# A change to a kernel

A Trainium2 kernel in raw Bass. Each change is traced through the code before it is run; then its result is given, and at the end why.

## The inputs

From the reference program:

~~~python
D_MODEL = 1024
BATCH = 1
SEQ = 512
DEPTH = 1
N_HEADS = 8
N_KV_GROUPS = 2
GROUP_SIZE = N_HEADS // N_KV_GROUPS
HEAD_DIM = 64
NSA_WIDTH = N_HEADS * HEAD_DIM
KV_WIDTH = N_KV_GROUPS * HEAD_DIM
CMP_STRIDE = 16
CMP_BLOCK = 2 * CMP_STRIDE
CMP_HIDDEN = 256
SEL_BLOCK = 64
SEL_PER_CMP = SEL_BLOCK // CMP_STRIDE
N_SELECT = 16
WINDOW = 512
Q_BLOCK = 128
LRU_WIDTH = 512
LRU_BLOCKS = 8
LRU_BLOCK_DIM = LRU_WIDTH // LRU_BLOCKS
CONV_WIDTH = 4
LRU_C = 8.0
N_BUCKETS = 32
MAX_DISTANCE = 128
N_BRANCHES = 2
EPS = 1e-6
NEG = -1e30
FORCE_SCORE = 1e9
IN_SIZES = (NSA_WIDTH, 6 * KV_WIDTH, NSA_WIDTH, 3 * N_HEADS, LRU_WIDTH, LRU_WIDTH, N_BRANCHES * D_MODEL)
D_IN = NSA_WIDTH + 6 * KV_WIDTH + NSA_WIDTH + 3 * N_HEADS + LRU_WIDTH + LRU_WIDTH + N_BRANCHES * D_MODEL
M_HEADS = 4
M_HEAD_DIM = 128
M_WIDTH = M_HEADS * M_HEAD_DIM
CHUNK = 64
D_HEADS = 4
D_HEAD_DIM = 64
D_V_DIM = 2 * D_HEAD_DIM
D_WIDTH = D_HEADS * D_V_DIM
ROPE_THETA = 500000.0
ROPE_DIM = D_HEAD_DIM // 4
def setup_inputs(seed=0):
    out = dict(first_inputs(seed))
    for name, value in second_inputs(seed + 1).items():
        if name != "x":
            out[name + "_2"] = value
    return out
def setup_inputs(seed=0):
    import zlib
    import numpy as np
    out = dict(_drawn_inputs(seed))
    spreads = {}
    factors = {'q_norm_gain': 7.312,
     'k_norm_gain': 5.484,
     'cmp_b1': 7.085,
     'lru_ba': 8.0,
     'lru_bx': 8.0,
     'norm1_w_2': 6.824,
     'b_igate_2': 64.0,
     'conv_b_2': 57.942,
     'mlstm_norm_w_2': 5.03,
     'q_norm_w_2': 8.0,
     'k_norm_w_2': 8.0,
     'lam_q1_2': 64.0,
     'lam_k1_2': 64.0,
     'lam_q2_2': 8.0,
     'lam_k2_2': 8.0,
     'subln_w_2': 4.897,
     'norm2_w_2': 2.866,
     'b_rg_2': 6.79,
     'b_re_2': 5.318}
    for name, (base, spread) in spreads.items():
        noise = np.random.default_rng([zlib.crc32(name.encode()), seed]).standard_normal(out[name].shape)
        drawn = base * np.exp(spread * noise) if base else spread * noise
        out[name] = __import__('jax').numpy.asarray(drawn.astype(out[name].dtype))
    for name, factor in factors.items():
        out[name] = (out[name] * factor).astype(out[name].dtype)
    return out
~~~

## The kernel

This version passes the check below. Parts that the changes do not touch are left out, as marked.

~~~python
import numpy as np
import concourse.bass as bass
from concourse import mybir
F32 = mybir.dt.float32
I32 = mybir.dt.int32
U32 = mybir.dt.uint32
ALU = mybir.AluOpType
ACT = mybir.ActivationFunctionType
AX = mybir.AxisListType
S, D = 512, 1024
NT = 4
NEG = -1e30
# ... lines 13 to 60 left out
    def __init__(self, sem, step=1):
        self.sem, self.step, self.n, self.values = sem, step, 0, {}
    def up(self, *name):
        self.n += self.step
        self.values[name] = self.n
        return self.sem, self.step
    def at(self, *name):
        return self.sem, self.values.get(name, 0)
# ... lines 69 to 71 left out
        self.free, self.filled = (free, n), (full, 1)
        self.full, self.read, self.out = (full, n + 1), (free, 1), (free, n + 1)
# ... lines 74 to 80 left out
    def take(self, lo, hi, *name):
        i = self.turn.get((lo, hi), lo)
        self.turn[lo, hi] = lo + (i + 1 - lo) % (hi - lo)
        u = self.uses[name] = Use(self.aps[i], self.fulls[i], self.frees[i], self.n[i])
        self.n[i] += 1
        return u
    def use(self, *name):
        return self.uses.get(name) or Use(self.aps[0], self.fulls[0], self.frees[0], 0)
# ... lines 89 to 91 left out
    def wait_ge(self, sem, value):
        if self.seen.get(str(sem), 0) < value:
            self.e.wait_ge(sem, value)
            self.seen[str(sem)] = value
# ... lines 96 to 98 left out
    def take(self, *a, **k):
        return self
# ... lines 101 to 106 left out
def fv(ap, dims):
    return bass.AP(ap.tensor, ap.offset, [list(ap.ap[0])] + [list(d) for d in dims])
def r128(ap):
    return ap.rearrange("(r c) -> r c", c=128)
def build(nc, A, out, CD, COFF, CSMALL):
    counts = []
    def sig(*names, step=1):
        made = [Count(nc.alloc_semaphore(n), step) for n in names]
        counts.extend(made)
        return made if len(made) > 1 else made[0]
# ... lines 117 to 119 left out
    X = sbuf("X", NT * D)
    HT = sbuf("HT", 8 * S)
    COLA, COLB = sbuf("COLA", 128), sbuf("COLB", 128)
    GBC = sbuf("GBC", 2048)
    SM = sbuf("SM", 2720)
    WIQ = sbuf("W0", 4160)
    W = [WIQ[:, 0:4096]] + [sbuf(f"W{i}", 4096) for i in range(1, 4)]
    AR = 22552
    AN = sbuf("AN", AR)
    B = Banks([nc.alloc_psum_tensor(f"PS{i}", [128, 512], F32).ap() for i in range(8)],
              [nc.alloc_semaphore(f"bank{i}_full") for i in range(8)],
              [nc.alloc_semaphore(f"bank{i}_free") for i in range(8)])
# ... lines 132 to 140 left out
    xs = X.rearrange("p (i d) -> p i d", i=NT)
    hT = HT.rearrange("p (c t) -> p c t", c=8)
    ident, ones = k("ident"), k("ones")
    eps, one = k("eps"), k("one")
    def tile(i):
        return slice(i * 128, (i + 1) * 128)
    def wv(slot, kc, nw):
        return W[slot][:, 0:kc * nw].rearrange("p (c n) -> p c n", c=kc)
    def wsrc(w, n0, nw):
        return w.rearrange("(c p) n -> p c n", p=128)[:, :, n0:n0 + nw]
    def cols(tile, items):
        place, n = {}, 0
# ... lines 153 to 158 left out
    cb, nB = cols(COLB, [("n1", 8), ("n2", 8), ("conv_w", 32), ("conv_b", 8), ("subln", 1), ("mn", 4), ("bada", 48)])
# ... lines 160 to 175 left out
    KN, RD, SH, SIN, COS = (small(32) for _ in range(5))
# ... lines 177 to 182 left out
    HS2, HR2, HS3, HR3 = (small(32) for _ in range(4))
    COLI, COLM = (small(16).rearrange("p (j h) -> p j h", j=4) for _ in range(2))
    IFT = small(32).rearrange("p (i n) -> p i n", i=4)
    DEN, DM, DRS, SUB = small(4), small(64), small(16), small(1)
# ... lines 187 to 192 stand in the diff
        nonlocal o
        a = AN[:, o:o + n]
        o += n
# ... lines 196 to 200 left out
    PB = [area(512) for _ in range(4)]
# ... lines 202 to 238 left out
    w1in, w2in = A["w_in"], A["w_in_2"][0]
    xn2 = AN[:, 0:4096].rearrange("p (i d) -> p i d", i=NT)
    o = 0
    QM = area(2048).rearrange("p (c t) -> p c t", c=4)
    KM = area(2048).rearrange("p (c t) -> p c t", c=4)
    VA = area(4 * 516).rearrange("p (i h d) -> p i h d", i=4, h=4)
    OM = area(2048).rearrange("p (i d) -> p i d", i=4)
    QDR = area(2048).rearrange("p (i d) -> p i d", i=4)
    KDR = area(2048).rearrange("p (i d) -> p i d", i=4)
    VD = area(2048).rearrange("p (i d) -> p i d", i=4)
# ... lines 249 to 251 left out
    PB2 = [area(512) for _ in range(4)]
    PT2 = [area(512) for _ in range(2)]
    CV = [area(516) for _ in range(2)]
# ... lines 255 to 259 left out
    RA = [PB2[3], PT2[0], PT2[1], CV[0]]
    CI = CV[1][0:4, 0:512]
    SQ2 = VD.rearrange("p i d -> p (i d)")
# ... lines 263 to 269 stand in the diff
    SB = [kdr[:, 0:1280], omf[:, 0:1280]]
# ... lines 271 to 279 stand in the diff
    offs = [0, 512, 896, 1152]
    msc = 128.0 ** -0.5
    o = 0
# ... lines 283 to 288 left out
    O1, O2 = (area(128).rearrange("p (i n) -> p i n", i=4) for _ in range(2))
# ... lines 290 to 315 left out
    W0, W1 = small(4), small(4)
# ... lines 317 to 319 left out
    flagi = small(1).bitcast(I32)
    COL, ROW, WHOLE, NONE_ = (small(8) for _ in range(4))
    x_in = sig(*[f"x{i}_in" for i in range(NT)], step=16)
# ... lines 323 to 328 stand in the diff
    exp_in = sig(*[f"expert{i}_in" for i in range(NE)], step=16)
    mod_out, mod_back = sig("mod_out", "mod_back", step=16)
    part_in = sig("ada_half0_in", "ada_half1_in", step=16)
    b1_in = sig("b1_in", step=16)
    stage_in = sig(*[f"stage{i}_in" for i in range(4)], step=16)
    xg_in = sig(*[f"xg{i}_in" for i in range(4)], step=16)
    yo_out = sig(*[f"yo{i}_out" for i in range(2)], step=16)
    ones_set, norm_act, norm_dve = sig("ones_set", "norm_act", "norm_dve")
    hn_act, hn_dve, conv_dve, cmp_act, cmp_dve = sig("hn_act", "hn_dve", "conv_dve", "cmp_act", "cmp_dve")
    spl_act, spl_dve, rope_act, rope_dve = sig("spl_act", "spl_dve", "rope_act", "rope_dve")
    lru_act, lru_dve, gate_act = sig("lru_act", "lru_dve", "gate_act")
# ... lines 340 to 343 left out
    res_dve, on_act, on_dve = sig("res_dve", "on_act", "on_dve")
    if_act, if_dve = sig("if_act", "if_dve")
    rot_act, rot_dve = sig("rot_act", "rot_dve")
    qk_dve, qk_act, set_dve = sig("qk_dve", "qk_act", "set_dve")
    mw_dve, mw_act, den_act, den_dve, hm_act = sig("mw_dve", "mw_act", "den_act", "den_dve", "hm_act")
    dmax_dve, dexp_act, diff_dve, hd_act = sig("dmax_dve", "dexp_act", "diff_dve", "hd_act")
    om_act, om_dve = sig("om_act", "om_dve")
    rt_act, rt_dve = sig("rt_act", "rt_dve")
    moe_act, more_dve = sig("moe_act", "more_dve")
    def sp_x(sp, ws):
        for i in range(NT):
            sp.dma_start(xs[:, i, :], A["x"][0, tile(i), :]).then_inc(*x_in[i].up())
# ... lines 356 to 398 left out
    def pe_norm(pe, wp):
# ... lines 400 to 403 left out
        for i in range(NT):
            for q in range(2):
                u = B.take(0, 8, "xT", i, q)
                wp.wait_ge(*u.free)
                wp.wait_ge(*norm_dve.at("xn", i))
# ... lines 409 to 411 left out
    def act_norm(act, wa):
        for i in range(NT):
            wa.wait_ge(*x_in[i].at())
            act.activation(xn1[:, i, :], xs[:, i, :], ACT.Square, accum_out=SS[:, i:i + 1]).then_inc(*norm_act.up("sum", i))
            wa.wait_ge(*norm_act.at("sum", i))
            wa.wait_ge(*consts_in.at())
            act.activation(RS[:, i:i + 1], SS[:, i:i + 1], ACT.Sqrt, bias=eps, scale=1.0 / D).then_inc(*norm_act.up("root", i))
# ... lines 419 to 434 left out
            dve.tensor_scalar(xn1[:, i, :], xs[:, i, :], RS[:, i:i + 1], None, ALU.mult).then_inc(*norm_dve.up("xn", i))
# ... lines 436 to 587 left out
    def dve_conv(dve, wd, ms):
        cw, cbias = ca["conv_w"], ca["conv_b"]
# ... lines 590 to 709 left out
        dve.tensor_reduce(CS[0:31, :], CQ[0:31, :].rearrange("p (g d) -> p g d", g=2), AX.X, ALU.add).then_inc(*cmp_dve.up("sum"))
# ... lines 711 to 756 left out
        def step(n, ins):
            ins.then_inc(*spl_dve.up(n))
            wd.wait_ge(*spl_dve.at(n))
# ... lines 760 to 883 left out
        for step in range(STEPS):
# ... lines 885 to 1009 left out
            dve.tensor_reduce(CSM, scv, AX.X, ALU.add).then_inc(*sel_dve.up("sum", i))
# ... lines 1011 to 1031 left out
        for step in range(STEPS):
# ... lines 1033 to 1058 left out
        for step in range(NU + 2):
# ... lines 1060 to 1108 left out
        for step in range(STEPS):
# ... lines 1110 to 1168 left out
        for half in range(2):
# ... lines 1170 to 1192 left out
        for step in range(3, 32):
# ... lines 1194 to 1200 left out
        half, mh = divmod(m, 4)
# ... lines 1202 to 1230 left out
        for step in range(32):
# ... lines 1232 to 1244 left out
    def dve_merge1(dve, wd):
        for step in range(32):
# ... lines 1247 to 1267 left out
        for kx, nm in ((1, "n1"), (3, "n2")):
# ... lines 1269 to 1271 left out
            dve.tensor_tensor(MODC[:, kx, :], MODC[:, kx, :], cb[nm], ALU.mult).then_inc(*mod_dve.up("scale", kx))
# ... lines 1273 to 1281 left out
    def pe_turn_x(pe, wp, name, xn, i):
        for q in range(2):
            u = B.take(0, 8, name, i, q)
            wp.wait_ge(*u.free)
            wp.wait_ge(*on_dve.at(name, "xn", i))
# ... lines 1287 to 1289 left out
    def act_out(act, wa, name, xn, i, summed):
        wa.wait_ge(*summed)
        act.activation(xn[:, i, :], xs[:, i, :], ACT.Square, accum_out=SS[:, i:i + 1]).then_inc(*on_act.up(name, "sum", i))
        wa.wait_ge(*on_act.at(name, "sum", i))
        act.activation(RS[:, i:i + 1], SS[:, i:i + 1], ACT.Sqrt, bias=eps, scale=1.0 / D).then_inc(*on_act.up(name, "root", i))
# ... lines 1295 to 1303 left out
    def dve_norm_x(dve, wd, name, xn, i):
        wd.wait_ge(*on_act.at(name, "root", i))
        dve.reciprocal(RS[:, i:i + 1], RS[:, i:i + 1]).then_inc(*on_dve.up(name, "rs", i))
        wd.wait_ge(*on_dve.at(name, "rs", i))
        dve.tensor_scalar(xn[:, i, :], xs[:, i, :], RS[:, i:i + 1], None, ALU.mult).then_inc(*on_dve.up(name, "xn", i))
# ... lines 1309 to 1323 left out
    def act_out1(act, wa):
        for i in range(NT):
            if i == 0:
                wa.wait_ge(*B.use("pb", 7).full)
# ... lines 1328 to 1332 left out
    def dve_out1(dve, wd):
        for i in range(NT):
            for n in range(2):
                u = B.use("wo", i, n)
                xv = xs[:, i, n * 512:(n + 1) * 512]
                wd.wait_ge(*u.full)
                dve.tensor_tensor(xv, xv, u.ap, ALU.add).then_inc(*u.read)
            dve_norm_x(dve, wd, "xT2", xn2, i)
            if i:
                dve_turn_x(dve, wd, "xT2", 0, i - 1)
        dve_turn_x(dve, wd, "xT2", 0, 3)
    def wait_hT2(w, i):
        w.wait_ge(*B.use("xT2", i, 0).out)
        w.wait_ge(*B.use("xT2", i, 1).out)
# ... lines 1347 to 1363 stand in the diff
        wp.wait_ge(*ring[slot].at(name))
        wait_hT2(wp, i)
        for c in range(8):
            t = pe.matmul(u.ap, hT[:, c, tile(i)], wv(slot, 8, 512)[:, c, :], start=c == 0, stop=c == 7)
        t.then_inc(*u.filled)
    def pe_qd(pe, wp, i):
        u = [B.take(0, 8, "qd", i, n) for n in range(2)]
        wp.wait_ge(*u[0].free)
        wp.wait_ge(*u[1].free)
        wp.wait_ge(*ring[0].at("qd"))
# ... lines 1374 to 1380 left out
    def act_qd(act, wa, i):
        u = B.use("qd", i, 0)
        wa.wait_ge(*u.full)
        act.activation(IFT[:, i, :], u.ap[:, 0:8], ACT.Copy)
        act.activation(QDR[:, i, 0:252], u.ap[:, 8:260], ACT.Copy).then_inc(*u.read)
        u = B.use("qd", i, 1)
        wa.wait_ge(*u.full)
        act.activation(QDR[:, i, 252:512], u.ap[:, 0:260], ACT.Copy).then_inc(*u.read)
    def pe_block2(pe, wp):
# ... lines 1390 to 1396 stand in the diff
            wp.wait_ge(*B.use("qd", 3, 0).out)
# ... lines 1398 to 1415 stand in the diff
        wp.wait_ge(*if_act.at("em"))
        for j in range(4):
            pe.transpose(u.ap[:, 4 * j:4 * j + 4], CI[:, tile(j)], ident[0:4, 0:4])
            t = pe.transpose(u.ap[:, 16 + 4 * j:20 + 4 * j], EM[:, tile(j)], ident[0:4, 0:4])
        t.then_inc(*u.filled)
        for n, src in enumerate((QDR, KDR)):
            for h in range(4):
                u = B.take(0, 8, "dT", n, h)
                wp.wait_ge(*u.free)
                wp.wait_ge(*rot_dve.at("r2", n))
# ... lines 1426 to 1440 stand in the diff
        act.activation(IG, u.ap[0:4, :], ACT.Identity, bias=BIF[0:4, 0:1]).then_inc(*u.read)
        wa.wait_ge(*mt_dve.at("m", 7))
# ... lines 1443 to 1446 left out
        act.activation(TB_, TA, ACT.Abs).then_inc(*if_act.up("abs"))
        wa.wait_ge(*if_act.at("abs"))
# ... lines 1449 to 1473 stand in the diff
                wa.wait_ge(*u.full)
                wa.wait_ge(*rot_dve.at("r2", 1))
                act.activation(dst[:, h, :], u.ap, ACT.Copy, scale=0.125 if n == 0 else 1.0).then_inc(*u.read)
# ... lines 1477 to 1494 stand in the diff
        dve.tensor_tensor(sv, sv, fv(HR2, [[1, 32], [0, 64]]), ALU.mult).then_inc(*rot_dve.up("n", n))
        wd.wait_ge(*rot_dve.at("n", n))
        dve.tensor_tensor(sv, sv, fv(QKW[:, 64 * n:64 * n + 1], [[0, 32], [1, 64]]), ALU.mult).then_inc(*rot_dve.up("w", n))
        wd.wait_ge(*rot_dve.at("w", n))
        for x, (a, b) in enumerate(((r1, cosb), (r2, sinb), (r2, cosb), (r1, sinb))):
            dve.tensor_tensor(RT[x], a, b, ALU.mult).then_inc(*rot_dve.up("t", n, x))
        wd.wait_ge(*rot_dve.at("t", n, 3))
        dve.tensor_tensor(r1, RT[0], RT[1], ALU.subtract)
        dve.tensor_tensor(r2, RT[2], RT[3], ALU.add).then_inc(*rot_dve.up("r2", n))
    def dve_gates2(dve, wd):
        dve.memset(ONE4, 1.0).then_inc(*set_dve.up("one"))
# ... lines 1506 to 1508 left out
        dve.tensor_tensor(LF, TA, TB_, ALU.subtract).then_inc(*if_dve.up("lf"))
        wd.wait_ge(*if_dve.at("lf"))
        dve.tensor_tensor_scan(MR, LF, IG, 0.0, ALU.add, ALU.max).then_inc(*if_dve.up("mr"))
        wd.wait_ge(*set_dve.at("one"))
        for j in range(4):
            cs = slice(128 * j, 512)
            if j:
                wd.wait_ge(*if_dve.at("ra", j - 1))
            dve.tensor_tensor_scan(CUM[:, cs], ONE4[:, cs], LF[:, cs], 0.0, ALU.mult, ALU.add).then_inc(*if_dve.up("cum", j))
# ... lines 1518 to 1541 stand in the diff
        dve.tensor_copy(COLM.rearrange("p j h -> p (j h)"), u.ap[:, 16:32]).then_inc(*u.read)
    def pe_mlstm(pe, wp):
        for h in range(5):
            if h < 4:
                for j in range(4):
# ... lines 1547 to 1549 left out
                    pe.matmul(u.ap[:, 0:n], fv(ident[0:4, h:h + 1], [[0, 128]]), RA[j][0:4, 128 * j:512],
# ... lines 1551 to 1553 left out
                    wp.wait_ge(*qk_act.at(7))
                    pe.matmul(u.ap[:, 0:n], KM[:, h, tile(j)], QM[:, h, 128 * j:512], start=True, stop=True).then_inc(*u.filled)
                pe_tokens2(pe, wp, "vd", 2, h, 7, 8)
            if h:
# ... lines 1558 to 1564 stand in the diff
                        o0 = offs[j] + (i - j) * 128
                        t = pe.matmul(u.ap[:, 0:129], SB[(h - 1) % 2][:, o0:o0 + 128], VA[:, j, h - 1, :], start=j == 0, stop=j == i)
                    t.then_inc(*u.filled)
    def act_mlstm(act, wa):
        for h in range(5):
            if h < 4:
# ... lines 1571 to 1582 left out
                act.activation(VD[:, h, :], u.ap, ACT.Copy).then_inc(*u.read)
            if h:
                for i in range(NT):
                    u = B.use("mv", h - 1, i)
                    if h > 1:
                        wa.wait_ge(*B.use("mv", h - 2, i).out)
# ... lines 1589 to 1597 left out
    def dve_mlstm(dve, wd):
        for h in range(5):
            if h < 4:
                for j in range(4):
# ... lines 1602 to 1606 left out
                    if h > 1:
                        wd.wait_ge(*B.use("mv", h - 2, 3).full)
# ... lines 1609 to 1624 left out
    def pe_om(pe, wp, step):
        if step < 8:
# ... lines 1627 to 1629 left out
            wp.wait_ge(*ring[3].at("om"))
# ... lines 1631 to 1637 left out
    def pe_turn_h(pe, wp, name, src, i, ready, lo=7, hi=8):
# ... lines 1639 to 1644 left out
    def act_om(act, wa, step):
# ... lines 1646 to 1648 left out
        if step < 8 and step % 2:
            u = B.use("om", step // 2)
            if step == 1:
                wa.wait_ge(*B.use("mv", 3, 3).full)
            wa.wait_ge(*u.full)
            act.activation(OM[:, step // 2, :], u.ap, ACT.Copy).then_inc(*u.read)
        if step == 8:
            wa.wait_ge(*B.use("om", 3).out)
            act.activation(omf, omf, ACT.Sigmoid).then_inc(*om_act.up("om"))
    def dve_om(dve, wd, step):
        if step == 0:
            wd.wait_ge(*om_act.at("root"))
            dve.reciprocal(HR3[:, 0:16], HR3[:, 0:16]).then_inc(*om_dve.up("r"))
        if 9 <= step < 13:
            i = step - 9
            wd.wait_ge(*om_dve.at("r"))
            wd.wait_ge(*om_act.at("om"))
# ... lines 1666 to 1669 left out
            t.then_inc(*om_dve.up("gated", i))
# ... lines 1671 to 1682 left out
        for step in range(ND + 3):
# ... lines 1684 to 1710 left out
    def act_diff(act, wa):
        for step in range(ND + 3):
            act_om(act, wa, step)
            u = step - 2
            if 0 <= u < ND and u % 2:
# ... lines 1716 to 1719 left out
                act.activation(PT2[1][:, 0:n], b.ap[:, 0:n], ACT.Copy).then_inc(*b.read)
# ... lines 1721 to 1739 left out
    def dve_difference(dve, wd, u):
# ... lines 1741 to 1743 left out
        s0, s1 = DM[:, c8 + 2:c8 + 3], DM[:, c8 + 6:c8 + 7]
        p = PB2[u % 4][:, 0:n]
        wd.wait_ge(*B.use("dqk", u, 1).out)
        dve.reciprocal(s1, s1).then_inc(*diff_dve.up("r1", u))
        wd.wait_ge(*diff_dve.at("r1", u))
        dve.scalar_tensor_tensor(out=s1, in0=s1, scalar=NLAM, in1=s0, op0=ALU.mult, op1=ALU.mult).then_inc(*diff_dve.up("s1", u))
        wd.wait_ge(*diff_dve.at("s1", u))
        dve.scalar_tensor_tensor(out=p, in0=SB2[u % 2][:, 0:n], scalar=s1, in1=p, op0=ALU.mult, op1=ALU.add).then_inc(*diff_dve.up("p", u))
        dve.reciprocal(DRS[:, 4 * i + h:4 * i + h + 1], s0).then_inc(*diff_dve.up("r0", u))
    def dve_diff(dve, wd):
        for step in range(ND + 3):
# ... lines 1755 to 1764 left out
            if step < ND:
                i, h = DUNITS[step]
                n = (i + 1) * 128
                for m in range(2):
# ... lines 1769 to 1774 left out
                    if i:
                        dve.tensor_reduce(m2, b.ap[:, 0:n - 128], AX.X, ALU.max).then_inc(*dmax_dve.up("far", step, m))
# ... lines 1777 to 1782 left out
            if 0 <= u < ND and DUNITS[u][1] == 3:
                i = DUNITS[u][0]
                b = B.use("dacc", i)
                if i == 0:
                    wd.wait_ge(*B.use("dT", 1, 3).full)
                    wd.wait_ge(*B.use("mqk", 3, 3).out)
                    dve.tensor_scalar(SUB, cb["subln"], 1.0 - LAM0, None, ALU.mult).then_inc(*set_dve.up("sub"))
                wd.wait_ge(*diff_dve.at("r0", 4 * i + 3))
                wd.wait_ge(*b.full)
# ... lines 1792 to 1800 stand in the diff
                ws.wait_ge(*B.use(("vd", "om")[part], 3).full)
            else:
                ws.wait_ge(*B.use("prod", part - 2, 1, 4).full)
            w = W[2 + part % 2].rearrange("p (g c n) -> p g c n", g=2, c=8)
            for n, g0 in enumerate((3592, 4616)):
# ... lines 1806 to 1811 stand in the diff
        w = W[2 + g % 2].rearrange("p (g c n) -> p g c n", g=2, c=8)[:, n]
        return [w[:, 4 * b:4 * b + 4, 128 * a:128 * a + 128] for a in range(2) for b in range(2)]
    def gate_to(g, n):
        return [by_tile(PB2[x]) if n else MT2[:, 2 * g + x] for x in range(2)]
    def by_tile(a):
        return a.rearrange("p (i t) -> p i t", t=128)
    def pool_halves(pool, wg):
# ... lines 1819 to 1833 stand in the diff
                s1, s2, s4 = WS[n]
                wg.wait_ge(*ring[2 + g % 2].at("g2", g))
                if g:
# ... lines 1837 to 1841 left out
                step((g, n, 1), pool.tensor_tensor(s1, a21, a22, ALU.add))
                step((g, n, 2), pool.tensor_tensor(s2, s1, a11, ALU.subtract))
                step((g, n, 3), pool.tensor_tensor(a21, a11, a21, ALU.subtract))
                step((g, n, 4), pool.tensor_tensor(s4, a12, s2, ALU.subtract))
    def pe_gate_pair(pe, wp, g, n):
        a11, a12, a21, a22 = gate_w(g, n)
# ... lines 1848 to 1854 stand in the diff
            wp.wait_ge(*u.free)
            if x == 6:
                wp.wait_ge(*win_pool.at(g, n, 4))
# ... lines 1858 to 1860 left out
    def act_gate_pair(act, wa, g, n):
# ... lines 1862 to 1868 left out
        act.activation(P1C[n], u.ap[:, 0:256], ACT.Copy).then_inc(*u.read)
# ... lines 1870 to 1875 left out
    def dve_gate_first(dve, wd, g, n):
# ... lines 1877 to 1884 left out
        dve.tensor_tensor(U4[n], u.ap[:, 0:256], U2[n], ALU.add).then_inc(*win_dve.up(g, n, "U4"))
    def dve_gate_pair(dve, wd, g, n):
# ... lines 1887 to 1899 left out
        wd.wait_ge(*win_dve.at(g, n, "U4"))
        wd.wait_ge(*u.full)
        dve.tensor_tensor(g0[:, 2:4], by_tile(u.ap[:, 0:256]), by_tile(U4[n]), ALU.add).then_inc(*u.read)
# ... lines 1903 to 1924 left out
    def act_merge2(act, wa):
        wa.wait_ge(*hd_act.at(3, 3))
        act.activation(HR3[:, 16:32], HS3[:, 16:32], ACT.Sqrt, bias=eps, scale=1.0 / 128).then_inc(*om_act.up("root2"))
        wa.wait_ge(*set_dve.at("sub"))
# ... lines 1929 to 1936 left out
    def dve_merge2(dve, wd):
        wd.wait_ge(*om_act.at("root2"))
        dve.reciprocal(HR3[:, 16:32], HR3[:, 16:32]).then_inc(*om_dve.up("r2"))
        wd.wait_ge(*om_dve.at("r2"))
        for i in range(NT):
            v = HD[:, i, :].rearrange("p (h d) -> p h d", d=128)
            dve.tensor_tensor(v, v, fv(HR3[:, 16 + 4 * i:17 + 4 * i], [[1, 4], [0, 128]]), ALU.mult).then_inc(*om_dve.up("hd", i))
        wd.wait_ge(*B.use("dqk", ND - 1, 1).full)
        def gated(g, n):
# ... lines 1946 to 2015 left out
                pool.tensor_tensor(PRE[i], PRE[i - 1], O1[:, i - 1, :], ALU.add).then_inc(*pre_pool.up(i, "half"))
# ... lines 2017 to 2070 left out
    def act_evict_x3(act, wa, i):
# ... lines 2072 to 2075 left out
        act.activation(XT3[1][:, i % 2].rearrange("p c t -> p (c t)"), u.ap, ACT.Copy).then_inc(*u.read)
    def act_square(act, wa, i, n):
        wa.wait_ge(*res_dve.at(i, n))
        act.activation(XN[:, i, 512 * n:512 * n + 512], xs[:, i, 512 * n:512 * n + 512], ACT.Square,
                       accum_out=SS2[:, 2 * i + n:2 * i + n + 1]).then_inc(*on_act.up("sq3", i, n))
    def act_out2(act, wa):
        for i in range(NT):
            act_square(act, wa, i, 0)
        for i in range(NT):
            act_evict_x3(act, wa, i)
            act_square(act, wa, i, 1)
            wa.wait_ge(*on_act.at("sq3", i, 1))
            wa.wait_ge(*on_dve.at("half", i))
            act.activation(RS[:, i:i + 1], SS2[:, 2 * i + 1:2 * i + 2], ACT.Sqrt, bias=BS[:, i:i + 1],
                           scale=1.0 / D).then_inc(*on_act.up("root3", i))
            wa.wait_ge(*on_dve.at("rs3", i))
            act.activation(XN[:, i, :], xs[:, i, :], ACT.Copy, scale=RS[:, i:i + 1]).then_inc(*on_act.up("xn3", i))
            wa.wait_ge(*on_act.at("xn3", i))
# ... lines 2094 to 2099 stand in the diff
        if n:
            wd.wait_ge(*res_dve.at(3, 0))
            if i:
                wd.wait_ge(*res_dve.at(i - 1, 1))
        elif i:
# ... lines 2105 to 2112 left out
    def dve_root(dve, wd, i):
        wd.wait_ge(*on_act.at("root3", i))
        dve.reciprocal(RS[:, i:i + 1], RS[:, i:i + 1]).then_inc(*on_dve.up("rs3", i))
    def dve_half_sum(dve, wd, i):
        wd.wait_ge(*on_act.at("sq3", i, 0))
        dve.tensor_scalar(BS[:, i:i + 1], SS2[:, 2 * i:2 * i + 1], 1.0 / D, EPS, ALU.mult, ALU.add).then_inc(*on_dve.up("half", i))
    le = LG[:, :, 4:36]
    def dve_choose(dve, wd, i):
        def then(n, ins):
            ins.then_inc(*rt_dve.up(n, i))
# ... lines 2123 to 2125 left out
        wd.wait_ge(*on_dve.at("rs3", i))
# ... lines 2127 to 2183 left out
    def dve_route(dve, wd):
        def then(n, ins):
            ins.then_inc(*rt_dve.up(n))
# ... lines 2187 to 2189 left out
        dve.tensor_scalar(TID[:, 0:NP], u.ap[:, 0:NP], float(S), None, ALU.add).then_inc(*u.read)
# ... lines 2191 to 2193 left out
        then("s1", dve.tensor_reduce(G2, LX, AX.X, ALU.add))
# ... lines 2195 to 2201 left out
            then(("cw", n), dve.tensor_tensor(CW[n], oh, fv(w, [[1, 4], [0, 32]]), ALU.mult))
    def dve_counts(dve, wd):
        def then(n, ins):
            ins.then_inc(*rt_dve.up(n))
# ... lines 2206 to 2236 left out
    def wait_place(w, m, half=1):
# ... lines 2238 to 2257 left out
    def sp_expert(sp, ws, m, halves=(0, 1)):
# ... lines 2259 to 2467 left out
    def dve_further(dve, wd):
        def then(n, ins):
            ins.then_inc(*more_dve.up(n))
# ... lines 2471 to 2502 left out
        dve.tensor_scalar(TID[:, NP:NTILE], u.ap[:, 0:NOV], float(S), None, ALU.add).then_inc(*u.read)
# ... lines 2504 to 2518 left out
        ws = Waits(sp)
# ... lines 2520 to 2532 left out
    def pool_program(pool):
        wg = Waits(pool)
        pool_loads(pool, wg)
        pool_line(pool, wg)
# ... lines 2537 to 2542 stand in the diff
        pool_tiles(pool, wg, 0, NP)
        wg.wait_ge(*rt_dve.at("flag"))
# ... lines 2545 to 2554 left out
        wp = Waits(pe)
# ... lines 2556 to 2586 left out
        wa = Waits(act)
# ... lines 2588 to 2619 left out
        wd = Waits(dve)
# ... lines 2621 to 2667 left out
def program(nc, shapes):
    table, off, n = constants()
    A = {}
    for name in NAMES:
        shape, dt = shapes[name]
        A[name] = nc.dram_tensor(f"in_{name}", shape, dt, kind="ExternalInput").ap()
# ... lines 2674 to 2689 left out
~~~

## The check

Each version is built for the chip and then run in the instruction-level simulator with its race detector on. The run must end, and the outputs must be finite and agree with the reference within bounds. A version can fail by a data race, a semaphore race, a deadlock, NaN or inf, wrong values, a read of memory that it has not written, or a refusal by the build. The simulator fills memory that was never written with NaN and refuses most reads of bytes that still belong to an earlier tile.

## Change 1, to the kernel above

~~~diff
--- before.py
+++ after.py
@@ -187,6 +187,7 @@
     MODC = small(32).rearrange("p (k c) -> p k c", k=4)
     scr = nc.dram_tensor("scr_line", [8, 2, 1024], F32).ap()
     xnd = nc.dram_tensor("scr_xn", [S, D], F32).ap()
+    xd = nc.dram_tensor("scr_x", [S, D], F32).ap()
     modd = nc.dram_tensor("scr_mod", [2, D], F32).ap()
     o = 0
     def area(n):
@@ -263,7 +264,7 @@
     RT = [AN[:, QKDo + 2048 + 256 * n:QKDo + 2048 + 256 * (n + 1)].rearrange("p (i h f) -> p i h f", i=4, h=8)
           for n in range(4)]
     omf = OM.rearrange("p i d -> p (i d)")
-    CB = [omf[:, 516 * n:516 * n + 516] for n in range(2)]
+    CB = [omf[:, 0:1030], WIQ[:, 3072:4102]]
     HM, HD = QDR, KDR
     kdr = KDR.rearrange("p i d -> p (i d)")
     WB = [kdr[:, 1280:1792], PB2[0]]
@@ -271,9 +272,8 @@
     SB2 = [CV[0][:, 0:512], CV[1][:, 0:512]]
     HMT, HDT = QM, KM
     half_t = [hT[:, 4 * a:4 * a + 4, 256 * b:256 * b + 256] for a in range(2) for b in range(2)]
-    TS = [omf[:, 1024 * n:1024 * n + 1024].rearrange("p (c t) -> p c t", c=4) for n in range(2)]
-    TS.append(half_t[1])
-    TS.append(fv(VA[:, 0, 1, 0:1], [[516, 4], [1, 256]]))
+    TS = [X[:, 1024 * n:1024 * n + 1024].rearrange("p (c t) -> p c t", c=4) for n in range(4)]
+    WH = [[W[s][:, 1024 * x:1024 * x + 1024].rearrange("p (c f) -> p c f", c=4) for x in range(3)] for s in range(2)]
     WS = [[AN[:, QKDo + 5120 + 1536 * n + 512 * x:QKDo + 5632 + 1536 * n + 512 * x].rearrange("p (c f) -> p c f", c=4)
            for x in range(3)] for n in range(2)]
     P1C, U2, U3, U4 = ([SQ2[:, 1024 * n + 256 * x:1024 * n + 256 * x + 256] for n in range(2)] for x in range(4))
@@ -323,6 +323,8 @@
     consts_in, gain_in, line_in, rows_in, w2c_in, small_in, bd_in, bars_in, wr_in = sig(
         "consts_in", "gain_in", "line_in", "rows_in", "w2c_in", "small_in", "bd_in", "bars_in", "wr_in", step=16)
     line_out, line_back, xn_out = sig("line_out", "line_back", "xn_out", step=16)
+    x_spilled = sig(*[f"x{i}_spilled" for i in range(NT)], step=16)
+    x_back = sig(*[f"x{i}_back" for i in range(NT)], step=16)
     x_out = sig("x_half0_out", "x_half1_out", step=16)
     ring = sig(*[f"ring{i}_in" for i in range(4)], step=16)
     last_in = sig("last_chunks0_in", "last_chunks4_in", step=16)
@@ -1347,17 +1349,128 @@
     def sp_block2(sp, ws):
         ws.wait_ge(*B.use("pa", 7).full)
         sp.dma_start(WIQ.rearrange("p (c n) -> p c n", c=8), wsrc(w2in, 2048, 520)).then_inc(*ring[0].up("qd"))
+        for i in range(NT - 1):
+            sp_spill(sp, ws, i)
         ws.wait_ge(*B.use("wo", 3, 0).full)
         sp.dma_start(wv(2, 8, 512), wsrc(w2in, 2568, 512)).then_inc(*ring[2].up("kd"))
         ws.wait_ge(*B.use("wo", 3, 1).full)
-        sp.dma_start(wv(3, 8, 512), wsrc(w2in, 0, 512)).then_inc(*ring[3].up("cm", 0))
-        ws.wait_ge(*B.use("qd", 3, 1).full)
-        sp.dma_start(wv(0, 8, 512), wsrc(w2in, 512, 512)).then_inc(*ring[0].up("cm", 1))
+        sp.dma_start(wv(3, 8, 512), wsrc(w2in, 0, 512)).then_inc(*ring[3].up("cm0"))
+        sp_spill(sp, ws, NT - 1)
+        ws.wait_ge(*B.use("kd", 4).full)
+        sp.dma_start(wv(2, 8, 512), wsrc(w2in, 512, 512)).then_inc(*ring[2].up("cm1"))
         sp.dma_start(wv(1, 8, 512), wsrc(w2in, 1024, 512)).then_inc(*ring[1].up("va"))
-        ws.wait_ge(*B.use("kd", 3).full)
+        ws.wait_ge(*B.use("cm0", 4).full)
+        sp.dma_start(wv(3, 8, 512), wsrc(w2in, 1536, 512)).then_inc(*ring[3].up("om"))
+        ws.wait_ge(*B.use("cm1", 4).full)
         sp.dma_start(wv(2, 8, 512), wsrc(w2in, 3080, 512)).then_inc(*ring[2].up("vd"))
-        ws.wait_ge(*B.use("cm", 3).full)
-        sp.dma_start(wv(3, 8, 512), wsrc(w2in, 1536, 512)).then_inc(*ring[3].up("om"))
+    def sp_spill(sp, ws, i):
+        ws.wait_ge(*B.use("wo", i, 0).out)
+        ws.wait_ge(*B.use("wo", i, 1).out)
+        sp.dma_start(xd[tile(i), :], xs[:, i, :]).then_inc(*x_spilled[i].up())
+    win2_pool, win2_dve = sig("halves_pool", "halves_dve")
+    HALVES = (("kd", 2, 1, True), ("cm0", 3, 0, False), ("cm1", 2, 0, False), ("va", 1, 0, True))
+    slot_of = {name: (slot, ws_) for name, slot, ws_, _ in HALVES}
+    def half_w(slot):
+        w = wv(slot, 8, 512)
+        return [w[:, 4 * b:4 * b + 4, 256 * a:256 * a + 256] for a in range(2) for b in range(2)]
+    def half_dst(name):
+        if name == "kd":
+            return [KDR[:, 2 * j:2 * j + 2, 256 * a:256 * a + 256] for a in range(2) for j in range(2)]
+        if name == "va":
+            return [VA[:, 2 * j:2 * j + 2, 2 * a:2 * a + 2, 0:128] for a in range(2) for j in range(2)]
+        return [fv(CB[a][:, 3 + 256 * j:4 + 256 * j], [[515, 2], [1, 256]]) for a in range(2) for j in range(2)]
+    def half_src(u, name):
+        if name == "va":
+            return u.ap.rearrange("p (t h d) -> p t h d", t=2, h=2)
+        return u.ap.rearrange("p (t d) -> p t d", t=2)
+    def wait_halves(w, name):
+        for x in (2, 3, 5, 4):
+            w.wait_ge(*B.use(name, x).out)
+    def pool_block2(pool, wg):
+        def step(n, ins):
+            ins.then_inc(*win2_pool.up(*n))
+            wg.wait_ge(*win2_pool.at(*n))
+        b11, b12, b21, b22 = half_t
+        wait_hT2(wg, 3)
+        for i, (a, b) in enumerate(((b12, b11), (b22, TS[0]), (b22, b12), (b21, TS[1]))):
+            wg.wait_ge(*x_spilled[i].at())
+            wg.wait_ge(*on_act.at("xT2", "sum", i))
+            wg.wait_ge(*on_dve.at("xT2", "xn", i))
+            step(("T", i + 1), pool.tensor_tensor(TS[i], a, b, ALU.subtract))
+        earlier = None
+        for name, slot, place, _ in HALVES:
+            a11, a12, a21, a22 = half_w(slot)
+            s1, s2, s4 = WH[place]
+            wg.wait_ge(*ring[slot].at(name))
+            if name == "kd":
+                wg.wait_ge(*B.use("pb", 7).full)
+            elif name == "cm0":
+                wg.wait_ge(*B.use("qd", 3, 1).full)
+            else:
+                wg.wait_ge(*B.use(earlier, 6).full)
+                wg.wait_ge(*B.use(earlier, 5).full)
+            step((name, 1), pool.tensor_tensor(s1, a21, a22, ALU.add))
+            step((name, 2), pool.tensor_tensor(s2, s1, a11, ALU.subtract))
+            if name in ("cm1", "va"):
+                wg.wait_ge(*B.use(earlier, 3).full)
+            step((name, 4), pool.tensor_tensor(s4, a12, s2, ALU.subtract))
+            step((name, 3), pool.tensor_tensor(a21, a11, a21, ALU.subtract))
+            earlier = name
+    def pe_half(pe, wp, name, x):
+        _, slot, place, tokens = [h for h in HALVES if h[0] == name][0]
+        a11, a12, a21, a22 = half_w(slot)
+        b11, b12, b21, b22 = half_t
+        s1, s2, s4 = WH[place]
+        s, t = {1: (a11, b11), 6: (s2, TS[1]), 2: (a12, b21), 5: (s1, TS[0]), 3: (s4, b22), 7: (a21, TS[2]),
+                4: (a22, TS[3])}[x]
+        u = B.take(0, 8, name, x)
+        wp.wait_ge(*u.free)
+        wp.wait_ge(*ring[slot].at(name))
+        wait_hT2(wp, 3)
+        if x in (6, 5, 7, 4):
+            wp.wait_ge(*win2_pool.at("T", {5: 1, 6: 2, 7: 3, 4: 4}[x]))
+        if x in (6, 5, 3, 7):
+            wp.wait_ge(*win2_pool.at(name, {6: 2, 5: 1, 3: 4, 7: 3}[x]))
+        for half in range(2):
+            r = slice(128 * half, 128 * half + 128)
+            for c in range(4):
+                if tokens:
+                    m = pe.matmul(u.ap[:, 256 * half:256 * half + 256], t[:, c, r], s[:, c, :], start=c == 0, stop=c == 3)
+                else:
+                    m = pe.matmul(u.ap[:, 256 * half:256 * half + 256], s[:, c, r], t[:, c, :], start=c == 0, stop=c == 3)
+        m.then_inc(*u.filled)
+    def act_half(act, wa, name):
+        u = B.use(name, 1)
+        wa.wait_ge(*u.full)
+        act.activation(half_dst(name)[0], half_src(u, name), ACT.Copy).then_inc(*u.read)
+    def dve_half(dve, wd, name, x):
+        c11, c12, c21, c22 = half_dst(name)
+        u = B.use(name, x)
+        v = half_src(u, name)
+        wd.wait_ge(*u.full)
+        if x == 6:
+            wd.wait_ge(*B.use(name, 1).out)
+            if name == "cm1":
+                wd.wait_ge(*qk_dve.at(3, 3))
+            dve.tensor_tensor(c21, v, c11, ALU.add).then_inc(*u.read)
+        if x == 2:
+            wd.wait_ge(*B.use(name, 6).out)
+            dve.tensor_tensor(c11, v, c11, ALU.add).then_inc(*u.read)
+        if x == 5:
+            wd.wait_ge(*B.use(name, 6).out)
+            dve.tensor_tensor(c12, v, c21, ALU.add).then_inc(*win2_dve.up(name, "U4"))
+        if x == 3:
+            wd.wait_ge(*win2_dve.at(name, "U4"))
+            dve.tensor_tensor(c12, v, c12, ALU.add).then_inc(*u.read)
+        if x == 7:
+            wd.wait_ge(*win2_dve.at(name, "U4"))
+            dve.tensor_tensor(c21, v, c21, ALU.add).then_inc(*u.read)
+            wd.wait_ge(*u.out)
+            u = B.use(name, 5)
+            dve.tensor_tensor(c22, half_src(u, name), c21, ALU.add).then_inc(*u.read)
+        if x == 4:
+            wd.wait_ge(*B.use(name, 5).out)
+            dve.tensor_tensor(c21, v, c21, ALU.add).then_inc(*u.read)
     def pe_tokens2(pe, wp, name, slot, i, lo=0, hi=8):
         u = B.take(lo, hi, name, i)
         wp.wait_ge(*u.free)
@@ -1390,7 +1503,7 @@
         pe_qd(pe, wp, 1)
         pe_qd(pe, wp, 2)
         pe_qd(pe, wp, 3)
-        pe_tokens2(pe, wp, "kd", 2, 0)
+        pe_half(pe, wp, "kd", 1)
         for n, name in enumerate(("i", "f")):
             u = B.take(0, 8, name)
             wp.wait_ge(*u.free)
@@ -1398,18 +1511,11 @@
             for i in range(NT):
                 t = pe.transpose(u.ap[0:4, tile(i)], IFT[:, i, 4 * n:4 * n + 4], ident)
             t.then_inc(*u.filled)
-        for i in range(1, NT):
-            pe_tokens2(pe, wp, "kd", 2, i)
-        for mm_ in range(8):
-            u = B.take(0, 8, "cm", mm_)
-            slot = (3, 0)[mm_ // 4]
-            wp.wait_ge(*u.free)
-            wp.wait_ge(*ring[slot].at("cm", mm_ // 4))
-            for c in range(8):
-                t = pe.matmul(u.ap, wv(slot, 8, 512)[:, c, tile(mm_ % 4)], hT[:, c, :], start=c == 0, stop=c == 7)
-            t.then_inc(*u.filled)
-        for i in range(NT):
-            pe_tokens2(pe, wp, "va", 1, i)
+        for x in (6, 2, 5, 3, 7, 4):
+            pe_half(pe, wp, "kd", x)
+        for name in ("cm0", "cm1", "va"):
+            for x in (1, 6, 2, 5, 3, 7, 4):
+                pe_half(pe, wp, name, x)
         u = B.take(0, 8, "ci")
         wp.wait_ge(*u.free)
         wp.wait_ge(*if_dve.at("ra", 3))
@@ -1426,15 +1532,15 @@
                 for i in range(NT):
                     t = pe.transpose(u.ap[:, tile(i)], src[:, i, tile(h)], ident)
                 t.then_inc(*u.filled)
-    def act_kd(act, wa, i):
-        u = B.use("kd", i)
-        wa.wait_ge(*u.full)
-        act.activation(KDR[:, i, :], u.ap, ACT.Copy).then_inc(*u.read)
+    def act_silu2(act, wa, mm_):
+        v = (QM, KM)[mm_ // 4][:, mm_ % 4, :]
+        wa.wait_ge(*qk_dve.at(mm_, 3))
+        act.activation(v, v, ACT.Silu).then_inc(*qk_act.up(mm_))
     def act_block2(act, wa):
         act_qd(act, wa, 1)
         act_qd(act, wa, 2)
         act_qd(act, wa, 3)
-        act_kd(act, wa, 0)
+        act_half(act, wa, "kd")
         u = B.use("i")
         wa.wait_ge(*u.full)
         wa.wait_ge(*small_in.at())
@@ -1449,25 +1555,22 @@
         act.activation(TB_, TB_, ACT.Exp, scale=-1.0).then_inc(*if_act.up("exp"))
         wa.wait_ge(*if_act.at("exp"))
         act.activation(TB_, TB_, ACT.Ln, bias=one[0:4]).then_inc(*if_act.up("ln"))
+        act_rotate(act, wa, 0)
         wa.wait_ge(*if_dve.at("ra", 3))
         act.activation(EM, MR, ACT.Exp, scale=-1.0).then_inc(*if_act.up("em"))
-        for i in range(1, NT):
-            act_kd(act, wa, i)
-        for mm_ in range(8):
-            u = B.use("cm", mm_)
-            dst = (QM, KM)[mm_ // 4]
-            wa.wait_ge(*u.full)
-            if mm_ > 1:
-                wa.wait_ge(*qk_dve.at(mm_ - 2, 3))
-            act.activation(CB[mm_ % 2][:, 3:515], u.ap, ACT.Copy).then_inc(*u.read)
-            wa.wait_ge(*qk_dve.at(mm_, 3))
-            act.activation(dst[:, mm_ % 4, :], dst[:, mm_ % 4, :], ACT.Silu).then_inc(*qk_act.up(mm_))
-            if mm_ % 4 == 3:
-                act_rotate(act, wa, mm_ // 4)
-        for i in range(NT):
-            u = B.use("va", i)
-            wa.wait_ge(*u.full)
-            act.activation(VA[:, i, :, 0:128], u.ap.rearrange("p (h d) -> p h d", h=4), ACT.Copy).then_inc(*u.read)
+        act_root(act, wa, 0)
+        act_rotate(act, wa, 1)
+        act_half(act, wa, "cm0")
+        act_root(act, wa, 1)
+        act_silu2(act, wa, 0)
+        act_silu2(act, wa, 1)
+        wa.wait_ge(*qk_dve.at(1, 3))
+        act_half(act, wa, "cm1")
+        for mm_ in range(2, 6):
+            act_silu2(act, wa, mm_)
+        act_half(act, wa, "va")
+        act_silu2(act, wa, 6)
+        act_silu2(act, wa, 7)
         for n, dst in enumerate((QDT, KDT)):
             for h in range(4):
                 u = B.use("dT", n, h)
@@ -1477,18 +1580,22 @@
     def act_rotate(act, wa, n):
         if n:
             wa.wait_ge(*rot_dve.at("sum", 0))
-        wa.wait_ge(*(B.use("kd", 3).out if n else B.use("qd", 3, 1).out))
+            wait_halves(wa, "kd")
+        else:
+            wa.wait_ge(*B.use("qd", 3, 1).out)
         act.activation(SQ2, (QDR, KDR)[n].rearrange("p i d -> p (i d)"), ACT.Square).then_inc(*rot_act.up("sq", n))
+    def act_root(act, wa, n):
         wa.wait_ge(*rot_dve.at("sum", n))
         act.activation(HR2, HS2, ACT.Sqrt, bias=eps, scale=1.0 / 64).then_inc(*rot_act.up("root", n))
+    def dve_rotate_sum(dve, wd, n):
+        wd.wait_ge(*rot_act.at("sq", n))
+        dve.tensor_reduce(HS2, SQ2.rearrange("p (n d) -> p n d", d=64), AX.X, ALU.add).then_inc(*rot_dve.up("sum", n))
     def dve_rotate(dve, wd, n):
         src = (QDR, KDR)[n]
         sv = src.rearrange("p i (h d) -> p (i h) d", d=64)
         s4 = src.rearrange("p i (h d) -> p i h d", d=64)
         r1, r2 = s4[:, :, :, 0:8], s4[:, :, :, 8:16]
         cosb, sinb = fv(COS, [[8, 4], [0, 8], [1, 8]]), fv(SIN, [[8, 4], [0, 8], [1, 8]])
-        wd.wait_ge(*rot_act.at("sq", n))
-        dve.tensor_reduce(HS2, SQ2.rearrange("p (n d) -> p n d", d=64), AX.X, ALU.add).then_inc(*rot_dve.up("sum", n))
         wd.wait_ge(*rot_act.at("root", n))
         dve.reciprocal(HR2, HR2).then_inc(*rot_dve.up("r", n))
         wd.wait_ge(*rot_dve.at("r", n))
@@ -1518,24 +1625,53 @@
             wd.wait_ge(*if_dve.at("cum", j))
             dve.tensor_tensor(CI[:, tile(j)], IG[:, tile(j)], CUM[:, tile(j)], ALU.subtract).then_inc(*if_dve.up("ci", j))
             dve.tensor_tensor(RA[j][0:4, cs], CUM[:, cs], MR[:, cs], ALU.subtract).then_inc(*if_dve.up("ra", j))
+    def dve_conv2(dve, wd, mm_):
+        cw, cbias = cb["conv_w"], cb["conv_b"]
+        a, dst = mm_ % 4 // 2, (QM, KM)[mm_ // 4][:, mm_ % 4, :]
+        c = CB[a][:, 515 * (mm_ % 2):515 * (mm_ % 2) + 515]
+        name = ("cm0", "cm1")[mm_ // 4]
+        wd.wait_ge(*B.use(name, (3, 4)[a]).out)
+        wd.wait_ge(*B.use(name, (2, 5)[a]).out)
+        wd.wait_ge(*set_dve.at("zero", a, mm_ % 2))
+        dve.tensor_scalar(dst, c[:, 3:515], cw[:, 24 + mm_:25 + mm_], cbias[:, mm_:mm_ + 1],
+                          ALU.mult, ALU.add).then_inc(*qk_dve.up(mm_, 0))
+        for j in range(3):
+            wd.wait_ge(*qk_dve.at(mm_, j))
+            dve.scalar_tensor_tensor(out=dst, in0=c[:, j:j + 512], scalar=cw[:, 8 * j + mm_:8 * j + mm_ + 1],
+                                     in1=dst, op0=ALU.mult, op1=ALU.add).then_inc(*qk_dve.up(mm_, j + 1))
     def dve_block2(dve, wd):
+        dve.memset(VA[:, :, :, 128:129], 1.0).then_inc(*set_dve.up("va"))
+        for a in range(2):
+            if a:
+                wd.wait_ge(*B.use("qd", 3, 1).full)
+            for n in range(2):
+                dve.memset(CB[a][:, 515 * n:515 * n + 3], 0.0).then_inc(*set_dve.up("zero", a, n))
+        dve_half(dve, wd, "kd", 6)
         dve_gates2(dve, wd)
-        for n in range(2):
-            dve.memset(CB[n][:, 0:3], 0.0).then_inc(*set_dve.up("zero", n))
-        dve.memset(VA[:, :, :, 128:129], 1.0).then_inc(*set_dve.up("va"))
-        wd.wait_ge(*set_dve.at("zero", 1))
-        cw, cbias = cb["conv_w"], cb["conv_b"]
-        for mm_ in range(8):
-            c, dst = CB[mm_ % 2], (QM, KM)[mm_ // 4][:, mm_ % 4, :]
-            wd.wait_ge(*B.use("cm", mm_).out)
-            dve.tensor_scalar(dst, c[:, 3:515], cw[:, 24 + mm_:25 + mm_], cbias[:, mm_:mm_ + 1],
-                              ALU.mult, ALU.add).then_inc(*qk_dve.up(mm_, 0))
-            for j in range(3):
-                wd.wait_ge(*qk_dve.at(mm_, j))
-                dve.scalar_tensor_tensor(out=dst, in0=c[:, j:j + 512], scalar=cw[:, 8 * j + mm_:8 * j + mm_ + 1],
-                                         in1=dst, op0=ALU.mult, op1=ALU.add).then_inc(*qk_dve.up(mm_, j + 1))
-            if mm_ % 4 == 3:
-                dve_rotate(dve, wd, mm_ // 4)
+        for x in (2, 5, 3):
+            dve_half(dve, wd, "kd", x)
+        dve_rotate_sum(dve, wd, 0)
+        dve_half(dve, wd, "kd", 7)
+        dve_rotate(dve, wd, 0)
+        dve_half(dve, wd, "kd", 4)
+        dve_rotate_sum(dve, wd, 1)
+        dve_half(dve, wd, "cm0", 6)
+        dve_half(dve, wd, "cm0", 2)
+        dve_rotate(dve, wd, 1)
+        for g, name in enumerate(("cm0", "cm1")):
+            if g:
+                dve_half(dve, wd, name, 6)
+                dve_half(dve, wd, name, 2)
+            dve_half(dve, wd, name, 5)
+            dve_half(dve, wd, name, 3)
+            dve_conv2(dve, wd, 4 * g)
+            dve_conv2(dve, wd, 4 * g + 1)
+            dve_half(dve, wd, name, 7)
+            dve_half(dve, wd, name, 4)
+            dve_conv2(dve, wd, 4 * g + 2)
+            dve_conv2(dve, wd, 4 * g + 3)
+        for x in (6, 2, 5, 3, 7, 4):
+            dve_half(dve, wd, "va", x)
         u = B.use("ci")
         wd.wait_ge(*u.full)
         dve.tensor_copy(COLI.rearrange("p j h -> p (j h)"), u.ap[:, 0:16])
@@ -1558,7 +1694,7 @@
                 for i in range(NT):
                     u = B.take(5, 7, "mv", h - 1, i)
                     wp.wait_ge(*u.free)
-                    wp.wait_ge(*B.use("va", 3).out)
+                    wait_halves(wp, "va")
                     wp.wait_ge(*set_dve.at("va"))
                     for j in range(i + 1):
                         wp.wait_ge(*B.use("mqk", h - 1, j).out)
@@ -1792,9 +1928,9 @@
                 dve.tensor_tensor(HD[:, i, :].rearrange("p (h d) -> p h d", d=128), b.ap.rearrange("p (h d) -> p h d", d=128),
                                   fv(DRS[:, 4 * i:4 * i + 1], [[1, 4], [0, 128]]), ALU.mult).then_inc(*b.read)
     def sp_merge2(sp, ws):
-        ws.wait_ge(*B.use("cm", 7).full)
+        ws.wait_ge(*B.use("va", 4).full)
+        ws.wait_ge(*qk_dve.at(7, 3))
         sp.dma_start(wv(0, 4, 1024), wsrc(A["w_br_m_2"][0], 0, 1024)).then_inc(*ring[0].up("pm"))
-        ws.wait_ge(*B.use("va", 3).full)
         sp.dma_start(wv(1, 4, 1024), wsrc(A["w_br_d_2"][0], 0, 1024)).then_inc(*ring[1].up("pd"))
         for part in range(4):
             if part < 2:
@@ -1806,6 +1942,10 @@
                 sp.dma_start(w[:, n], wsrc(w2in, g0 + 256 * part, 256)).then_inc(*ring[2 + part % 2].up("g2", part))
         for n in range(2):
             ws.wait_ge(*B.use("prod", 2 + n, 1, 4).full)
+            if n:
+                for i in range(NT):
+                    ws.wait_ge(*x_spilled[i].at())
+                    sp.dma_start(xs[:, i, :], xd[tile(i), :]).then_inc(*x_back[i].up())
             sp.dma_start(wv(2 + n, 8, 512), wsrc(A["w_out_2"][0], 512 * n, 512)).then_inc(*ring[2 + n].up("wo2", n))
     win_act, win_dve, win_pool = sig("win_act", "win_dve", "win_pool")
     def gate_w(g, n):
@@ -1819,15 +1959,6 @@
         def step(n, ins):
             ins.then_inc(*win_pool.up(*n))
             wg.wait_ge(*win_pool.at(*n))
-        b11, b12, b21, b22 = half_t
-        wait_hT2(wg, 3)
-        wg.wait_ge(*B.use("om", 3).full)
-        wg.wait_ge(*om_dve.at("gated", 3))
-        step(("T", 1), pool.tensor_tensor(TS[0], b12, b11, ALU.subtract))
-        step(("T", 2), pool.tensor_tensor(TS[1], b22, TS[0], ALU.subtract))
-        step(("T", 3), pool.tensor_tensor(TS[2], b22, b12, ALU.subtract))
-        wg.wait_ge(*B.use("mv", 3, 3).full)
-        step(("T", 4), pool.tensor_tensor(TS[3], b21, TS[1], ALU.subtract))
         for g in range(4):
             for n in range(2):
                 a11, a12, a21, a22 = gate_w(g, n)
@@ -1848,7 +1979,7 @@
         b11, b12, b21, b22 = half_t
         s1, s2, s4 = WS[n]
         wp.wait_ge(*ring[2 + g % 2].at("g2", g))
-        wp.wait_ge(*win_pool.at("T", 4))
+        wp.wait_ge(*win2_pool.at("T", 4))
         for x, s, t in ((1, a11, b11), (6, s2, TS[1]), (5, s1, TS[0]), (2, a12, b21), (7, a21, TS[2]), (3, s4, b22),
                         (4, a22, TS[3])):
             u = B.take(0, 6, "prod", g, n, x)
@@ -2094,6 +2225,7 @@
             act.dma_start(xnd[tile(i), :], XN[:, i, :]).then_inc(*xn_out.up())
     def dve_residual(dve, wd, i, n):
         tmp = YO[0][:, 512:1024]
+        wd.wait_ge(*x_back[i].at())
         u = B.use("wo2", i, n)
         xv = xs[:, i, n * 512:(n + 1) * 512]
         wd.wait_ge(*u.full)
@@ -2537,6 +2669,7 @@
         pool_b1(pool, wg)
         pool_bd(pool, wg)
         pool_attention(pool, wg)
+        pool_block2(pool, wg)
         pool_halves(pool, wg)
         pool_mod(pool, wg)
         pool_before(pool, wg)
~~~

### Trace

1. Hunks in order.
 - `xd` is DRAM scratch [512,1024].
 - `CB` becomes two 1030-column buffers, one in OM and one at WIQ 3072:4102.
 - `TS` moves into X, four blocks of 1024 columns. `WH` is three 1024-column blocks in each of W[0] and W[1].
 - Eight DMA semaphores appear, `x_spilled` and `x_back`, plus `halves_pool` and `halves_dve`.
 - `sp_block2` spills x and reorders ring slots: kd→2, cm0→3, cm1→2, va→1, om→3, vd→2.
 - New Winograd helpers run on Pool, PE, Act and DVE.
 - `pe_block2`, `act_block2` and `dve_block2` are reordered, and the rotation is split into sum, root and rotate.
 - The mlstm wait on va changes, and so do the `sp_merge2` waits. Pool T steps leave `pool_halves`. The residual waits on `x_back`.

2. Algebra. `half_w` gives a11=(k1,n1), a12=(k2,n1), a21=(k1,n2), a22=(k2,n2). `half_t` gives b11, b12, b21, b22 by (k,token). Pool forms s1=a21+a22, s2=s1-a11, s4=a12-s2, a21:=a11-a21; T1=b12-b11, T2=b22-T1, T3=b22-b12, T4=b21-T2. DVE: c21=P1+P6, c11=P1+P2, c12=P5+U2 then +P3, c21+=P7, c22=P5+c21, c21+=P4. T4 has the negated sign, so adding P4 is right. This is Winograd's form exactly.

3. Shapes. With tokens True, lhsT is t[:,c,r] (128 tokens) and rhs is 256 columns of s. The output half is a token tile, and `half_dst("kd")` has [2,256] over tiles 2j. With tokens False the half is an n tile, stepped by 515 in CB. The last column is 515+3+511=1029, inside 1030. WIQ 3072+1030=4102 is inside 4160. VA gets [2,2,128] on both sides. One PSUM input per DVE op is legal, and Pool touches only SBUF.

4. Does the second half's `start=c == 0` destroy the first half? It clears the bank's written-bits, not the data (the Trainium skill, "PSUM — Partial Sum Buffer"). Half 0 has already taken its four matmuls, so nothing later accumulates there.

5. X reuse. TS[0] overwrites xs[:,0,:]. Readers are the spill, Act's Square and DVE's normalise. Pool waits `x_spilled[i]`, `on_act.at("xT2","sum",i)` and `on_dve.at("xT2","xn",i)`. The spill waits both `wo` outs, which are the residual adds. Reload: for n=1 SP waits `prod 3,1,4` full, the last PE read of TS, then `x_spilled[i]`, then loads. `dve_residual` waits `x_back[i]`. The full count of 16 means the data landed, and each DMA has its own semaphore.

6. W slots.
 - kd's sums go in W[1] after `pb 7` full. That pb is slot 1's previous tenant is inferred from `pa 7` guarding slot 0; the load is left out. va is loaded over W[1] after `kd 4` full; PE order is 1,6,2,5,3,7,4, so 4 is last.
 - cm0's sums go in W[0] 0:3072 after `qd 3,1` full.
 - cm1's s1 and s2 wait cm0 6 and 5 full, and s4 waits cm0 3 full. va does the same against cm1.
 - W[2] takes cm1 after `kd 4`, and vd after `cm1 4`. W[3] takes om after `cm0 4`.
 - Pool's in-place a21 is read by PE only at x=7, which waits (name,3).

7. CB[1] against `pm`. The load covers W0 0:4096, so conv 6 and 7 must be over and va's sums read. The printed waits are `va 4` full and `qk_dve.at(7,3)`. CB[1]'s zeros wait `qd 3,1` full.

8. CB refill for cm1. Act writes c11 in CB[0] after `qk_dve.at(1,3)`, and conv 0 and 1 are its readers. DVE x=6 writes c21 in CB[1] after `qk_dve.at(3,3)`. c12 and c22 are DVE writes after the same waits. Conv a=0 waits outs of 3 and 2 (c12, c11); a=1 waits 4 and 5 (c21, c22). Each covers the last write.

9. Bank 5 is read twice. U4 reads P5 with no bank release, and `u.read` comes at c22 during x=7. The next tenant waits `u.free`. With 8 banks, kd5's bank next serves cm0 3. DVE reaches kd 7 before it consumes any cm0 product, so nothing cycles. x=1 is released by Act, x=6 by DVE; each bank's counts are serialized by its next take.

10. Order for a deadlock.
 - Act: kd1, i/f, sq0, em, root0, sq1, cm0-1, root1, silu 0-1, cm1-1, silu 2-5, va1, silu 6-7.
 - DVE: kd6, gates, kd 2,5,3, sum0, kd7, rotate0, kd4, sum1, cm0 6,2, rotate1, cm0 5,3, conv 0-1, 7,4, conv 2-3, cm1.
 - sum0 needs sq0, which needs only the qd evictions. sq1 needs the kd halves and sum0, all before DVE's sum1. cm0 6 needs Act's cm0-1, which follows sq1. root1 needs sum1, already issued. cm1 6 needs Act's cm1-1, which needs conv 1.
 - PE's va1 takes cm0 4's bank and va4 takes cm1 7's, both freed without va.
 - SP's spills wait only on wo outs. No cycle.

11. HS2 and HR2. DVE's sum1 overwrites HS2 after root0 read it, since rotate0 waited `root 0`. Act's root1 overwrites HR2 after sum1, queued behind rotate0's HR2 read. SQ2 for n=1 waits `sum 0`.

12. SQ2 is written by sq0 before the wait on `ra 3`. Do the gate rows (IG, TA, LF, MR) live in VD? Their placement is left out. The areas add up: VD ends at 14352, and 4096+2048+1024+1032 reaches AR=22552, so a 4096-column region sits after VD with room for eight 512-wide rows. RT is written only after root0, which follows the em read. Nothing printed puts the rows in VD.

13. Early memsets of VA and CB[0] now precede the gates. DVE has by then waited `wo 3` full, so PE is through with block 1's operands. xn2 is AN 0:4096, below VA at 4096. No clash is seen.

14. Removed Pool waits: om 3 full, gated 3, mv 3,3 full. They guarded TS in OM and VA, and hT's second quarter. Did they also guard WS at QKDo+5120? If QKDo is 14352, WS covers PB2[2] onwards, still used by differential unit 15, which comes after gated 3 (step 12). The old waits could not have guarded that. The guard must sit in left-out lines 1837 to 1841, which are unchanged.

15. hT2. Pool and PE wait `xT2 3` 0 and 1 outs, and earlier tiles were evicted before on queues that the skill calls strict FIFO. hT is no longer overwritten by TS[2], so om and vd lose no operand. `wait_halves` in the mlstm covers c11, c12, c22 and c21 of VA.

16. Semaphores grow by ten. The total cannot be formed, since NE and several `sig` lines are left out.

17. Weighing: no printed line yields a fault. The riskiest new access is Pool's write of TS over X, closed by `x_spilled`, `sum` and `xn` before it and by `x_back` after. Residual risk lies in sq0's early write of VD and other unseen placements, where a race would be the likeliest failure. The forecast is a pass.

Verdict before the run: it passes the check (chance of passing: 77 in 100).

### Result

The version passed the check. It also gave the right result on a Trainium2 chip.

## Why change 1 passed

A near version failed with a data race:

~~~text
RaceCondition: Single-core race (core 0)
WRITE(W0) without proper synchronization with prior op READ(W0) which is DVE instruction #779, but this WRITE is only synchronized with DVE instructions through #778.
Prior Instruction I-7074 : DVE TensorScalarPtr wait:S[qk_dve]>=15 out=[dt.float32@AN_set+1536:[[22552, 128], [1, 512]]] in=[dt.float32@W0_set+3589:[[4160, 128], [1, 512]], dt.float32@COLB_set+35:[[128, 128], [1, 1]], dt.float32@AN_set+1536:[[22552, 128], [1, 512]]] op0=AluOpType.mult reverse0=False op1=AluOpType.add reverse1=False apply_transpose=False is_tensor_scalar_addr=False is_scalar_tensor_tensor=True is_tensor_tensor_scan=False negate_second_output=False  update:S[qk_dve]++1
[cut]
~~~

From that version to this one:

~~~diff
--- before.py
+++ after.py
@@ -1451,6 +1451,9 @@
         if x == 6:
             wd.wait_ge(*B.use(name, 1).out)
+            if name == "cm1":
+                wd.wait_ge(*qk_dve.at(3, 3))
             dve.tensor_tensor(c21, v, c11, ALU.add).then_inc(*u.read)
         if x == 2:
+            wd.wait_ge(*B.use(name, 6).out)
             dve.tensor_tensor(c11, v, c11, ALU.add).then_inc(*u.read)
         if x == 5:
@@ -1461,4 +1464,5 @@
             dve.tensor_tensor(c12, v, c12, ALU.add).then_inc(*u.read)
         if x == 7:
+            wd.wait_ge(*win2_dve.at(name, "U4"))
             dve.tensor_tensor(c21, v, c21, ALU.add).then_inc(*u.read)
             wd.wait_ge(*u.out)
@@ -1466,4 +1470,5 @@
             dve.tensor_tensor(c22, half_src(u, name), c21, ALU.add).then_inc(*u.read)
         if x == 4:
+            wd.wait_ge(*B.use(name, 5).out)
             dve.tensor_tensor(c21, v, c21, ALU.add).then_inc(*u.read)
     def pe_tokens2(pe, wp, name, slot, i, lo=0, hi=8):
~~~

The tightest reuse is `CB[1]`, now `WIQ[:, 3072:4102]`. The convolution of `cm0` reads it, and the first `cm1` product written there by the Vector engine refills it. That write, `dve.tensor_tensor(c21, v, c11, ALU.add)`, is held by `wd.wait_ge(*qk_dve.at(3, 3))`.

The near version lacked that wait. Its message names DVE #779, reading `W0_set+3589`. Since 3072+515+2 = 3589, this is tap j=2 of `mm_` 3, whose output is `AN_set+1536`, or `QM[:, 3, :]`. Four increments per convolution make its wait 15 and its own increment 16, which is `qk_dve.at(3, 3)`. The convolution waited only for #778 before starting #779, and no Vector wait between #779 and the refill asked for 16. The writing instruction is cut; it is likely the `cm1` x=6 add, whose `.out` wait on product 1 reaches back only to `qk_dve.at(1, 3)`, value 8.

The deciding rule comes from the message: here the detector wants a semaphore wait or an explicit drain between a read and a later overwrite, even on one engine. The Trainium skill page on VectorE measures same-engine read-after-write as unsafe without one, but states no case for this write-after-read order. In the same hunk, `wd.wait_ge(*B.use(name, 6).out)` orders x=6's read of c11 before x=2 overwrites it.

The trace in hindsight. The forecast was right. Step 8 decided it: it names `qk_dve.at(3,3)` before x=6 writes c21 in CB[1], the very wait whose absence failed. Recounted and holding: column 1029, VD end 14352, total 22552, ten new semaphores, kd5's bank passing to cm0 3, va1 taking cm0 4's bank and va4 taking cm1 7's.

Step 17 ranked the write of TS over X above the CB[1] refill; the near failure points to the refill. Step 8 did not discuss the x=2 wait on product 6.

Steps 6 (tenant of slot 1), 12 (gate rows), 14 (guard in left-out lines) and 15 (earlier evictions) rest on unseen lines. The pass settles the doubts of 12, 14 and 16 for this version.

To carry over. When a convolution buffer is refilled by the same Vector engine that reads it, look for a wait that covers the last read, or an explicit drain, before the first overwrite, and count the wait's value; waits inside the read chain stop one instruction short.
